# A change to a kernel

A Trainium2 kernel in raw Bass. Each change is traced through the code before it is run; then its result is given, and at the end why.

## The inputs

From the reference program:

~~~python
D_MODEL = 1024
BATCH = 1
SEQ = 256
DEPTH = 2
ATT_HEADS = 8
ATT_QK_DIM = 64
ATT_V_DIM = 2 * ATT_QK_DIM
ATT_QK_WIDTH = ATT_HEADS * 2 * ATT_QK_DIM
ATT_WIDTH = ATT_HEADS * ATT_V_DIM
ROPE_THETA = 10000.0
Q_BLOCK = 128
CONV_WIDTH = 1024
CONV_KERNEL = 31
DN_HEADS = 8
DN_HEAD_DIM = 128
DN_WIDTH = DN_HEADS * DN_HEAD_DIM
DN_SHORT_CONV = 4
DN_CHUNK = 64
N_BRANCHES = 3
RMS_EPS = 1e-6
LN_EPS = 1e-5
IN_WIDTHS = (ATT_QK_WIDTH, ATT_QK_WIDTH, ATT_WIDTH, ATT_WIDTH,
             2 * CONV_WIDTH, CONV_WIDTH,
             DN_WIDTH, DN_WIDTH, DN_WIDTH, DN_WIDTH, DN_HEADS, DN_HEADS,
             N_BRANCHES * D_MODEL)
IN_DIM = sum(IN_WIDTHS)
_first_inputs = first_inputs
_narrow_inputs = first_inputs
CTX_LEN = 256
GRID_W = 64
N_HEADS = 8
N_KV_HEADS = 2
KV_GROUP = N_HEADS // N_KV_HEADS
HEAD_DIM = 128
ATTN_WIDTH = N_HEADS * HEAD_DIM
KV_WIDTH = N_KV_HEADS * HEAD_DIM
ROPE_AXIS_DIM = HEAD_DIM // 2
HYENA_WIDTH = D_MODEL // 2
HYENA_PROJ = 3 * HYENA_WIDTH
def setup_inputs(seed=0):
    out = dict(first_inputs(seed))
    for name, value in second_inputs(seed + 1).items():
        if name != "x":
            out[name + "_2"] = value
    return out
def setup_inputs(seed=0):
    import zlib
    import numpy as np
    out = dict(_drawn_inputs(seed))
    spreads = {}
    factors = {'ctx_2': 5.777,
     'b_mod_2': 5.959,
     'norm_mix_2': 3.162,
     'q_norm_2': 8.0,
     'k_norm_2': 8.0,
     'conv_b_2': 8.0,
     'filt_b1_2': 3.381,
     'filt_b2_2': 4.342,
     'filt_freq_2': 6.013,
     'norm_ffn_2': 2.822}
    for name, (base, spread) in spreads.items():
        noise = np.random.default_rng([zlib.crc32(name.encode()), seed]).standard_normal(out[name].shape)
        drawn = base * np.exp(spread * noise) if base else spread * noise
        out[name] = jnp.asarray(drawn.astype(out[name].dtype))
    for name, factor in factors.items():
        out[name] = (out[name] * factor).astype(out[name].dtype)
    return out
~~~

## The kernel

This version passes the check below. Parts that the changes do not touch are left out, as marked.

~~~python
import math
import numpy as np
import concourse.bass as bass
from concourse import mybir
from contextlib import ExitStack
P = 128
D = 1024
KD = D // P
T = 256
NT = T // P
DEPTH = 2
HEADS = 8
QK_DIM = 64
CONV_K = 31
SHORT_K = 4
# ... lines 16 to 20 left out
N_MOD = 6
# ... lines 22 to 24 left out
TILES = 16
RING = 4
# ... lines 27 to 29 left out
MOD_COLS = 32
MOD_TILES = P // MOD_COLS
# ... lines 32 to 34 left out
def constants():
# ... lines 36 to 41 left out
    c["until"] = (i[:, None] <= i[None, :]) * 1.0
    c["later"] = np.where(i[:, None] <= i[None, :], 0.0, NEG)
    causal = np.where(i[:, None] >= i[None, :], 0.0, NEG)
    c["causal1"] = np.concatenate([np.zeros((P, P)), causal], 1)
    lv = []
    for s in (1, 2, 4, 8, 16, 32, 64):
# ... lines 48 to 60 stand in the diff
        rot2[d + 1, d] = -1.0
        rot2[d, d + 1] = 1.0
    c["rot2"] = rot2
    t = np.arange(T)
    half = P // 2
    inv2 = (10000.0 ** (-np.arange(0, half, 2, dtype=f) / half)).astype(np.float32)
    ang = np.concatenate([(t // 64)[:, None].astype(np.float32) * inv2,
                          (t % 64)[:, None].astype(np.float32) * inv2], 1).astype(f)
# ... lines 69 to 75 stand in the diff
    z = np.concatenate([tt, np.cos(fr * w), -np.sin(fr * w)], 1)
    c["zT"] = np.concatenate([z.T, np.zeros((P - 33, T))], 0)
    deltas = np.abs(np.linspace(math.log(1e-2) / 1.5, math.log(1e-2) / 0.3, HY))
    dec = np.exp(-tt * deltas)
# ... lines 80 to 85 left out
    c["dft_fwd"] = rows(np.concatenate([re, im_n], 1))
# ... lines 87 to 89 left out
    c["dft_bwd"] = rows(np.concatenate([bre, bim], 1))
    ire, iim = 2.0 * np.cos(ph.T) / N_FFT, -2.0 * np.sin(ph.T) / N_FFT
    ire[0] *= 0.5
    iim[0] = np.cos(math.pi * t) / N_FFT
    c["idft"] = rows(np.concatenate([ire, iim], 0))
    for name, v in (("eps6", 1e-6), ("eps5", 1e-5), ("half_pi", math.pi / 2)):
        c[name] = np.full((P, 1), v)
# ... lines 97 to 103 stand in the diff
EARLY = ("ident", "rot2")
PARAM_W = {"norm_w": DEPTH * KD, "attn_subln_w": DEPTH, "conv_dw_w": DEPTH * KD * CONV_K,
           "conv_dw_b": DEPTH * KD, "conv_ln_w": DEPTH * KD, "conv_ln_b": DEPTH * KD,
           "dn_conv_w": DEPTH * 24 * SHORT_K, "dn_a_log": DEPTH * HEADS, "dn_dt_bias": DEPTH * HEADS,
           "dn_norm_w": DEPTH, "final_norm_w": KD, "lam_qk": DEPTH * 4 * QK_DIM, "w_ba": DEPTH * KD * 16,
# ... lines 109 to 118 left out
CONST_AT, N_CONST = starts(CONST_W)
N_KEPT = CONST_AT["decay"]
# ... lines 121 to 140 left out
MOD_PARTS = [(0, 3), (3, 5), (5, 6)]
# ... lines 142 to 160 left out
    both = []
    for row, turn, out in zip(spread(rows, len(outs)), spread([None] + turns[:-1], len(outs)), outs):
        both += turn + row + [out]
    both = [x for x in both if x] + turns[-1:]
# ... lines 165 to 202 left out
        add = lambda name, a, b: out.extend((name, l, i) for i in range(a, b))
# ... lines 204 to 221 left out
        add = lambda name, a, b: out.extend((name, l, i) for i in range(a, b))
# ... lines 223 to 235 left out
        for half in range(FF_PARTS[l]):
# ... lines 237 to 246 left out
DRAINED, count = {}, 0
for x in ORDER:
    count += x[0] not in ("dn", "hy2") and x not in LAST_ADDS
    DRAINED[x] = count
TAKEN = [x for x in ORDER if x not in LAST_ADDS
         and (x[0] in ("ag", "c_out", "az", "a_out", "w_out", "oa", "oh", "w_out2", "down")
              or (x[0] in ("gu", "d_out") and x[2] % 2) or (x[0] == "cz" and x[2] >= EARLY_CZ))]
TAKE = {x: q for q, x in enumerate(TAKEN)}
# ... lines 255 to 270 left out
def piece_table():
# ... lines 272 to 289 left out
    for t, m, place, reader, at, own in pieces:
        before = (t // TILES - RING + 1) * TILES
# ... lines 292 to 316 left out
def build(nc, w_stream, params, fw4, pos, xT, ctxT, consts, out):
# ... lines 318 to 325 left out
    with ctx:
# ... lines 327 to 331 left out
        def sem(name):
            if name not in made:
                made[name] = ctx.enter_context(nc.semaphore(name))
            return made[name]
# ... lines 336 to 343 left out
        WB_HI = sb("wb_hi", PARAM_W["w_ba"], dt=F32R)
        WB_LO = prm_r[:, PARAM_AT["w_ba"]:PARAM_AT["w_ba"] + PARAM_W["w_ba"]]
# ... lines 346 to 348 left out
        HL = typed("HL", START["H"], KD, 2 * T)
        HH = sb("HH", KD, 2 * T, dt=F32R)
        rstd = sb("rstd", 2 * T)
        take = sb("take", 4, 2 * T)
        hn = sb("hn", 2048)
        at_buf = sb("at_buf", 3072)
        sq = at_buf[:, 1024:3072]
        big = sb("big", 15616)
# ... lines 357 to 376 left out
        pg = ctx.enter_context(nc.psum_tensor("pg", [P, 4, 512], F32))
        ps = ctx.enter_context(nc.psum_tensor("ps", [P, 4, 512], F32))
        ps_flat = ps[:, :, :].rearrange("p a b -> p (a b)")
        def C(name, at=0, n=None):
            a = CONST_AT[name] + at
            return cst[:, a:a + (n or CONST_W[name])]
        DECAY, DFT_BWD = hn[:, 0:NT * HY], hn[:, NT * HY:NT * (HY + N_FFT)]
        def PR(name, at=0, n=1):
            a = PARAM_AT[name] + at
            return prm[:, a:a + n]
        sc = PR("lam_qk", 0, KD * MOD_COLS).rearrange("p (a b) -> p a b", a=KD)
        ident, ones, eps6, eps5 = C("ident"), C("ones"), C("eps6"), C("eps5")
        tab = C("tab1").rearrange("p (a b) -> p a b", a=2)
# ... lines 390 to 393 left out
            return ap.unsqueeze(2).broadcast_to([P, ap.shape[1], n])
        QK = cut(big, 0, 16, T)
        V = cut(big, 4096, NT, D)
        U = cut(big, 6144, KD, CONV_K - 1 + T)
# ... lines 398 to 403 stand in the diff
        CVH, CVL = HH[:, :, T:2 * T], XL[:, :, T:2 * T]
        AOH, AOL = HH[:, :, T:2 * T], cut(big_r, 0, 16, T)
        MGH, MGL = HH[:, :, T:2 * T], HL[:, :, T:2 * T]
# ... lines 407 to 410 left out
        DT0, LT0, IN0, LM0, LM1, TT0, TM, XS = (cut(big, 2048 + j * PAIRS, PAIRS) for j in range(8))
        DT1, LT1, IN1 = (cut(at_buf, 1536 + j * PAIRS, PAIRS) for j in range(3))
        VB, UG, VN = (cut(big, 6144 + j * PAIRS, PAIRS) for j in (0, 1, 3))
        LM = [LM0, LM1]
        DGATE = cut(big, 4096, KD, T)
        KBG, KDEC, NW, S1, QG0, EXR0 = (cut(at_buf, j * 2 * P, 2, P) for j in range(6))
        TT1, QG1, EXR1 = cut(hn, 0, PAIRS), cut(hn, PAIRS, 2, P), cut(hn, PAIRS + 2 * P, 2, P)
# ... lines 418 to 421 left out
        BA_ROWS, BA_T = ps[0:16, 3, 0:T], rstd[0:16, 0:T]
# ... lines 423 to 453 left out
        YFT = sq.rearrange("p (a b) -> p a b", a=4)
# ... lines 455 to 460 left out
        NORM_USER = {1: ("ag", 1, 0), 3: ("k2", 0, 0), 4: ("gu", 0, 0), 5: ("k2", 1, 0), 6: ("gu", 1, 0)}
# ... lines 462 to 465 left out
        ROPE2 = [16, 21]
        IT2 = [[(h, s, b) for h in range(HEADS) for s in range(n) for b in range(NT)] for n in N_SEQ]
        IT2_BASE = [0, len(IT2[0])]
# ... lines 469 to 475 stand in the diff
        DK_FIRST = 22
        LAST_SILU = 16
        MGQ = H[:, :, T:2 * T]
# ... lines 479 to 485 left out
        def x_done(i, m=KD - 2):
            name, l = {1: ("w_out", 0), 2: ("w_out", 1), 4: ("w_out2", 0), 5: ("down", 0), 6: ("w_out2", 1), 7: ("down", 1)}[i]
            return TAKE[name, l, m + (KD * (FF_PARTS[l] - 1) if name == "down" else 0)] + 1
# ... lines 489 to 491 left out
        def _(sp):
# ... lines 493 to 499 left out
            first, after = slice(0, CONST_AT["tab1"]), slice(early.stop, N_KEPT)
            sp.dma_start(cst[:, first], consts[:, first]).then_inc(sem("tables"), 16)
            sp.dma_start(cst[:, after], consts[:, after]).then_inc(sem("tables"), 16)
# ... lines 503 to 510 left out
        def _(pool):
# ... lines 512 to 530 left out
            def drained(name, l, i):
                ahead(CHUNK[name, l, i])
                pool.wait_ge(sem("drained"), DRAINED[name, l, i])
            def zero_conv_pad():
                pool.memset(U[:, :, 0:CONV_K - 1], 0.0).then_inc(sem("conv_pad"), 1)
            def conv_gate(l):
                for m in range(KD):
                    a, g = taken("ag", l, 2 * m), taken("ag", l, 2 * m + 1)
                    drained("ag", l, 2 * m + 1)
                    pool.tensor_tensor(U[:, m, CONV_K - 1:], take[:, a, 0:T], take[:, g, 0:T], MUL)\
                        .then_inc(sem("take_used"), 2)
            def times_z(name, l, m, branch, high, low):
# ... lines 543 to 545 left out
                else:
                    drained(name, l, m)
# ... lines 548 to 550 left out
                pool.tensor_tensor(low[:, m, :], branch[:, m, :], high[:, m, :].bitcast(F32), SUB).then_inc(sem("take_used"), 1)
# ... lines 552 to 562 left out
            def merge(name, l, m, first):
                g, y = taken(name, l, 2 * m), taken(name, l, 2 * m + 1)
                drained(name, l, 2 * m + 1)
                if first:
                    pool.tensor_tensor(MG[:, m, :], take[:, g, 0:T], take[:, y, 0:T], MUL).then_inc(sem("take_used"), 2)
                else:
                    link(pool.tensor_tensor(take[:, y, 0:T], take[:, g, 0:T], take[:, y, 0:T], MUL))
                    pool.tensor_tensor(MG[:, m, :], MG[:, m, :], take[:, y, 0:T], ADD).then_inc(sem("take_used"), 2)
            def add_to_x(name, l, n, first=0):
                for m in range(KD):
                    if (name, l, first + m) in LAST_ADDS:
                        continue
                    drained(name, l, first + m)
                    pool.tensor_tensor(X[:, m, 0:n], X[:, m, 0:n], take[:, taken(name, l, first + m), 0:n], ADD)\
                        .then_inc(sem("take_used"), 1)
            for l in range(DEPTH):
                if l:
                    pool.wait_ge(sem("take_used"), x_done(l))
# ... lines 581 to 603 left out
                    pool.tensor_tensor(MG[:, m, :], MG[:, m, :], take[:, y, 0:T], ADD).then_inc(sem("take_used"), 1)
# ... lines 605 to 616 left out
                    pool.tensor_tensor(MG2[m][:, 0:n], take[:, g, 0:n], take[:, y, 0:n], MUL).then_inc(sem("take_used"), 2)
# ... lines 618 to 621 left out
                    pool.tensor_tensor(MG2[m][:, 0:n], MG2[m][:, 0:n], take[:, y, 0:n], ADD).then_inc(sem("take_used"), 2)
# ... lines 623 to 629 left out
                            .then_inc(sem("take_used"), 1)
                    add_to_x("down", l, n, KD * part)
        @block.scalar
        def _(act):
# ... lines 634 to 649 left out
            def drain(j, dst, func=ACT.Copy, n=T, scale=1.0):
                act.activation(dst, ready(j)[:, 0:n], func, scale=scale).then_inc(sem("drained"), 1)
            def to_take(name, l, i, func=ACT.Copy, n=T, scale=1.0):
                q = TAKE[name, l, i]
                ahead(CHUNK[name, l, i])
                if q >= 4:
                    act.wait_ge(sem("take_used"), q - 3)
                drain(CHUNK[name, l, i], take[:, q % 4, 0:n], func, n, scale)
            def by_tanh(l, i):
                q = TAKE["c_out", l, i]
                ahead(CHUNK["c_out", l, i])
                act.wait_ge(sem("take_used"), q - 3)
                act.activation(take[:, q % 4, 0:T], ready(CHUNK["c_out", l, i])[:, 0:T], ACT.Tanh, scale=0.5).then_inc(sem("half_tanh"), 1)
                act.wait_ge(sem("half_tanh"), KD * l + i // 2 + 1)
                act.activation(take[:, q % 4, 0:T], take[:, q % 4, 0:T], ACT.Copy, bias=0.5, scale=0.5).then_inc(sem("drained"), 1)
            def drain_fill(items):
                for name, l, i in items:
                    if name == "mod":
                        k = MODS * l + i
                        if k >= 2:
                            act.wait_ge(sem("drained"), DRAINED[MOD_TURNS[k - 2]])
                        act.activation(mod_rows[:, i % 2, :], ready(CHUNK[name, l, i]), ACT.Copy).then_inc(sem("drained"), 1)
# ... lines 672 to 701 left out
            def hyena_in(l, j):
                n, ns = N_TOK[l], N_SEQ[l]
                w = (l * 12 + j) * HY_TAPS
                act.activation((X0, X1, VX)[j // 4][:, j % 4, 0:n], ready(CHUNK["hy2", l, j])[:, 0:n], ACT.Identity,
                               bias=PR("conv_b", l * 12 + j), scale=PR("conv_w", w + 1)).then_inc(sem("hy_first"), 1)
# ... lines 707 to 709 left out
            def inverse_root(dst, sums, eps, scale, done):
                roots[0] += 1
                act.activation(dst, sums, ACT.Ln, bias=eps, scale=scale).then_inc(sem("log_root"), 1)
                act.wait_ge(sem("log_root"), roots[0])
                act.activation(dst, dst, ACT.Exp, scale=-0.5).then_inc(sem(done), 1)
            def norm_square(i, m):
# ... lines 716 to 721 left out
                elif i and m == KD - 1:
                    act.wait_ge(sem("x_last"), (1, 2, 4, 5, 6, 7).index(i) + 1)
                elif i:
                    act.wait_ge(sem("take_used"), x_done(i, m))
# ... lines 726 to 734 left out
            def updates(i, put):
                for m in range(KD + 2):
# ... lines 737 to 739 left out
                        ahead(CHUNK[LAST_OF[i]])
                    if m == KD + 1:
                        log_exp_tables()
# ... lines 743 to 748 stand in the diff
                for k in range(KD):
                    if k == KD // 2:
                        drain_fill(norm_mods(i, "after"))
                    act.wait_ge(sem("normed"), KD * (i - 3) + k + 1)
                    for s in range(n // T):
                        ins = act.activation(HH[:, k, s * T:(s + 1) * T], H[:, k, s * T:(s + 1) * T], ACT.Identity,
                                             bias=mod[:, l, 3 * which * KD + k, s:s + 1])
                    ins.then_inc(sem("h_high"), 1)
            def high_part(i, k):
                act.wait_ge(sem("h_whole"), KD * SPLIT_NORMS.index(i) + k + 1)
                act.activation(HH[:, k, 0:N_NORM[i]], H[:, k, 0:N_NORM[i]], ACT.Copy).then_inc(sem("h_high"), 1)
            def hn_square(src):
                a, b = src.shape[1], src.shape[2]
                act.activation(sq[:, 0:a * b].rearrange("p (a b) -> p a b", a=a), src, ACT.Square)\
                    .then_inc(sem("hn_sq"), 1)
            def hn_root(i, cols, scale, first=0):
# ... lines 765 to 776 left out
            def filter_spectrum(l, parts):
                for ft in parts:
                    act.wait_ge(sem("kf_ready"), 4 * l + ft + 1)
                    act.activation(KFT[:, ft, :], ps[:, KF_BANKS[ft % 2], :], ACT.Copy).then_inc(sem("kf_done"), 1)
            def attention_exp(l, it):
# ... lines 782 to 784 left out
                for m in range(2):
                    ins = act.activation(AT_S[:, i % 2, m * T:m * T + e], AT_S[:, i % 2, m * T:m * T + e], ACT.Exp,
                                         bias=at_m[:, i % 2, m:m + 1], accum_out=at_l[:, i % 2, m:m + 1])
                ins.then_inc(sem("att_exp"), 1)
            def attention_turned(l, it):
# ... lines 790 to 794 left out
                act.activation(AT_T[:, i % 2, 0:e], ps[:, 2, 0:e], ACT.Copy).then_inc(sem("att_turned"), 1)
            def delta_gates(l):
                act.wait_ge(sem("abs_a"), l + 1)
                act.activation(BETA, BA[:, :, 0:HEADS], ACT.Tanh, scale=0.5).then_inc(sem("beta"), 1)
                log_exp_tables()
                act.activation(B1, B1, ACT.Exp, scale=-1.0).then_inc(sem("exp_abs"), 1)
                act.wait_ge(sem("exp_abs"), l + 1)
                act.activation(B2, B1, ACT.Ln, bias=1.0).then_inc(sem("ln_abs"), 1)
                act.wait_ge(sem("ln_abs"), l + 1)
                act.activation(GC, B2, ACT.Exp, scale=-1.0).then_inc(sem("over_abs"), 1)
            def delta_decay(l):
                sums = ready(CHUNK["decay", l, 0])[:, 0:2 * HEADS].rearrange("p (c h) -> p c h", c=NT)
                act.activation(BEG, sums, ACT.Exp)
                act.activation(NGC, sums, ACT.Copy, scale=-1.0).then_inc(sem("drained"), 1)
            def delta_exps(l, u):
# ... lines 810 to 813 left out
                for p in range(4):
                    h, c = 2 * u + p // 2, p % 2
                    ins = act.activation(DT[:, p * P:(p + 1) * P], DT[:, p * P:(p + 1) * P], ACT.Exp,
                                         bias=NGC[:, c, h:h + 1])
                ins.then_inc(sem("d_exp"), 1)
                act.activation(EXRS[u % 2], sums[:, :, 1, :], ACT.Exp).then_inc(sem("d_exr"), 1)
            def delta_turned(l, u):
                act.wait_ge(sem("d_t0"), 4 * l + u + 1)
                act.activation(TM, ps[:, 0, :], ACT.Copy).then_inc(sem("d_tm"), 1)
            def delta(l, u):
# ... lines 824 to 827 left out
                for s in range(1, 7):
                    fill()
                    act.wait_ge(sem("d_x"), 6 * i + s)
                    act.activation(XS, ps[:, 1, :], ACT.Copy).then_inc(sem("d_xs"), 1)
# ... lines 832 to 837 left out
                for hh in range(2):
                    ins = act.activation(VN[:, hh * P:(hh + 1) * P], ps[:, 2, (2 + hh) * P:(3 + hh) * P], ACT.Copy,
                                         scale=BETA[:, 0, 2 * u + hh:2 * u + hh + 1])
# ... lines 841 to 843 left out
                act.activation(S1, ps[:, 3, 0:2 * P].rearrange("p (a b) -> p a b", a=2), ACT.Copy).then_inc(sem("d_s1"), 1)
                fill()
                act.wait_ge(sem("d_v1"), i + 1)
                for hh in range(2):
                    ins = act.activation(VN[:, (2 + hh) * P:(3 + hh) * P], ps[:, 1, hh * P:(hh + 1) * P], ACT.Copy,
                                         scale=BETA[:, 1, 2 * u + hh:2 * u + hh + 1])
# ... lines 850 to 854 left out
                act.activation(DN[:, 2 * u:2 * u + 2, :], ps[:, 3, :].rearrange("p (a b) -> p a b", a=2), ACT.Copy).then_inc(sem("d_out"), 1)
# ... lines 856 to 859 left out
            ahead(0, CHUNK["ag", 0, 1])
# ... lines 861 to 866 left out
            act.activation(WB_HI[:, :], PR("w_ba", 0, PARAM_W["w_ba"]), ACT.Copy).then_inc(sem("wb_high"), 1)
            for l in range(DEPTH):
                for m in range(KD):
                    to_take("ag", l, 2 * m)
# ... lines 871 to 876 stand in the diff
                        act.wait_ge(sem("ang"), 2)
                        act.activation(tab[:, 0, :], RR[:, 0, :], ACT.Sin).then_inc(sem("rope_table"), 1)
                    if l == 0 and m == 3:
                        act.wait_ge(sem("lam_dots"), 1)
                        act.activation(lam[:, 0:4], lam[:, 0:4], ACT.Exp).then_inc(sem("lam_exp"), 1)
                        act.activation(sc[:, :, 0:2], PR("c", 0, 2 * KD).rearrange("p (a b) -> p a b", a=KD), ACT.Silu)\
# ... lines 883 to 890 stand in the diff
                def half_root(norms, half):
                    hn_root(HN_BASE1(l) + norms[half], 1024, 1.0, 1024)
                for j in range(24):
                    if j in DQ_AT:
                        half_root(DQ_N, DQ_AT.index(j))
                    if j == LN_SQUARE:
                        act.wait_ge(sem("ln_centered"), l + 1)
# ... lines 898 to 903 stand in the diff
                    if j == 12:
                        act.wait_ge(sem("dn_silu"), 24 * l + 8)
                        act.activation(MGQ, DN[:, 0:8, :], ACT.Square).then_inc(sem("hn_sq"), 2)
                    if j == 18:
                        act.wait_ge(sem("dn_silu"), 24 * l + 16)
                        act.activation(sq.rearrange("p (a b) -> p a b", a=8), DN[:, 8:16, :], ACT.Square).then_inc(sem("hn_sq"), 2)
# ... lines 910 to 914 left out
                act.activation(EXA, PR("dn_a_log", l * HEADS, HEADS), ACT.Exp).then_inc(sem("exp_a"), 1)
# ... lines 916 to 921 left out
                for m in range(KD):
                    if m == KD // 2:
                        drain_fill([("cz", l, 2)])
                    act.activation(CV[:, m, :], CV[:, m, :], ACT.Silu, bias=PR("conv_ln_b", l * KD + m),
                                   scale=PR("conv_ln_w", l * KD + m)).then_inc(sem("ln_silu"), 1)
# ... lines 927 to 952 left out
                for m in range(KD):
# ... lines 954 to 957 left out
                    act.activation(DNH[:, m, :], DN[:, m, :], ACT.Copy).then_inc(sem("dn_high"), 1)
# ... lines 959 to 963 left out
                if l == DEPTH - 1:
                    act.dma_start(hn[:, :], consts[:, N_KEPT:]).then_inc(sem("filter_tables"), 16)
                def merged_high(m):
                    act.wait_ge(sem("take_used"), TAKE["d_out", l, 2 * m + 1] + 1)
                    act.activation(MGH[:, m, :], MG[:, m, :], ACT.Copy).then_inc(sem("mg_high"), 1)
# ... lines 969 to 990 left out
            def attention2_exp(i, s):
                n = 2 * T if s == 0 else T
                act.wait_ge(sem("a2_max"), i + 1)
                act.activation(AT_S[:, i % 2, 0:n], ps[:, i % 2, 0:n], ACT.Exp, bias=at_m[:, i % 2, 0:1],
                               scale=P ** -0.5, accum_out=at_l[:, i % 2, 0:1]).then_inc(sem("a2_exp"), 1)
            def attention2_turned(i, s):
# ... lines 997 to 1000 left out
                act.activation(AT_T[:, i % 2, 0:n], ps[:, 2, 0:n], ACT.Copy).then_inc(sem("a2_turned"), 1)
            def attention2_high(l, h):
                act.wait_ge(sem("a2_out"), IT2_BASE[l] + NT * N_SEQ[l] * (h + 1))
                act.activation(A2H[l][h], Q2_[:, h, 0:N_TOK[l]], ACT.Copy).then_inc(sem("a2_high"), 1)
            def gated(name, l, i, m, which):
                q = TAKE[name, l, i]
                ahead(CHUNK[name, l, i])
                act.wait_ge(sem("take_used"), q - 3)
                src = ready(CHUNK[name, l, i])
                for s in range(N_SEQ[l]):
                    ins = act.activation(take[:, q % 4, s * T:(s + 1) * T], src[:, s * T:(s + 1) * T], ACT.Copy,
                                         scale=mod[:, l, which * KD + m, s:s + 1])
                ins.then_inc(sem("drained"), 1)
# ... lines 1014 to 1021 left out
                act.wait_ge(sem("drained"), DRAINED["k2", l, 1])
# ... lines 1023 to 1028 left out
                        act.wait_ge(sem("drained"), DRAINED["q2", l, j])
# ... lines 1030 to 1055 left out
                    act.wait_ge(sem("take_used"), TAKE["oh", l, 2 * m + 1] + 1)
# ... lines 1057 to 1075 left out
                    act.wait_ge(sem("take_used"), TAKE["gu", l, 2 * i + 1] + 1)
# ... lines 1077 to 1096 left out
        def _(dve):
# ... lines 1098 to 1133 left out
            def low_part(i, k):
                n = N_NORM[i]
                dve.wait_ge(sem("h_high"), KD * SPLIT_NORMS.index(i) + k + 1)
# ... lines 1137 to 1177 left out
            def moved_low(i, k, l, which):
                dve.wait_ge(sem("h_high"), KD * SPLIT_NORMS.index(i) + k + 1)
# ... lines 1180 to 1184 left out
            def head_norm(i, dst, gain, pieces=1, first=0):
                a, b = dst.shape[1] // pieces, dst.shape[2]
                dve.wait_ge(sem("hn_rms"), i + 1)
                for q in range(pieces):
                    if q:
                        yield
                    r = (ps_flat if in_place(i) else hn)[:, first + q * a * b:first + (q + 1) * a * b]
# ... lines 1192 to 1194 left out
            def all_of(pieces):
                for piece in pieces:
                    pass
# ... lines 1198 to 1206 stand in the diff
                        w = (l * KD + k) * CONV_K + t
                        acc = ps[:, m // 2 % 2, c * T:(c + 1) * T]
# ... lines 1209 to 1215 stand in the diff
            def sconv(l, j):
                before = (24 * l + j) * (SHORT_K - 2)
                for t in range(1, SHORT_K):
                    for c in range(2):
# ... lines 1220 to 1223 left out
                        else:
                            dve.wait_ge(sem("sconv_step"), before + 2 * (t - 2) + c + 1)
                        ins = dve.scalar_tensor_tensor(DN[:, k, t:T], pg[:, CHUNK["dn", l, k] % 4, 0:T - t], PR("dn_conv_w", w),
# ... lines 1227 to 1253 left out
            def attention_out(l, it):
                i = 2 * HEADS * l + it
                dve.wait_ge(sem("att_o"), i + 1)
                dve.tensor_copy(QK[:, it // 2, (it % 2) * P:(it % 2 + 1) * P], ps[:, 3, 0:P]).then_inc(sem("att_out"), 1)
            def half_norm(l, norms, half, rows, gain):
                all_of(head_norm(HN_BASE1(l) + norms[half], DN[:, rows + 4 * half:rows + 4 * half + 4, :], gain, 1, 1024))
            def early_z(l, m):
                z = EARLY_Z[m % 2]
                dve.wait_ge(sem("ln_silu"), KD * l + m + 1)
                dve.wait_ge(sem("drained"), DRAINED["cz", l, m // 2 * 2 + 1])
# ... lines 1264 to 1267 left out
            def double_z(l, m):
                t = take[:, TAKE["cz", l, m] % 4, 0:T]
                dve.wait_ge(sem("drained"), DRAINED["cz", l, m])
# ... lines 1271 to 1277 left out
            def delta_decay(l):
                dve.wait_ge(sem("drained"), DRAINED["decay", l, 0])
                dve.tensor_scalar(BETA, BETA, 0.5, 0.5, MUL, ADD).then_inc(sem("gates_done"), 1)
                dve.wait_ge(sem("gates_done"), l + 1)
            def level(l, u, s):
                dve.tensor_tensor(LM[s % 2].rearrange("p (a b) -> p a b", a=4), LTS[u % 2].rearrange("p (a b) -> p a b", a=4),
                                  rep(C("levels", s * P, P), 4), MUL).then_inc(sem("d_lm"), 1)
# ... lines 1285 to 1287 left out
                    ins = dve.tensor_scalar(UG[:, p * P:(p + 1) * P], C("until"), G[:, c, h:h + 1], None, MUL)
                ins.then_inc(sem("d_until"), 1)
            q4 = lambda ap: ap.rearrange("p (a b) -> p a b", a=4)
            def pre_decay(l, u):
                dve.wait_ge(sem("d_ug"), 4 * l + u + 1)
                dve.tensor_tensor(q4(DTS[u % 2]), q4(ps[:, 0, :]), rep(C("later"), 4), ADD).then_inc(sem("d_dt"), 1)
# ... lines 1294 to 1305 left out
                link(dve.tensor_tensor(q4(TT), q4(LTS[u % 2]), rep(C("levels", 0, P), 4), MUL))
# ... lines 1307 to 1383 left out
            ahead(CHUNK["ag", 0, 0])
            dve.wait_ge(sem("wb_high"), 1)
            dve.tensor_tensor(WB_LO, PR("w_ba", 0, PARAM_W["w_ba"]), WB_HI[:, :].bitcast(F32), SUB).then_inc(sem("wb_low"), 1)
            link(dve.tensor_copy(POSF, ANGI))
            link(dve.tensor_scalar(RR[:, 1, :], POSF, C("inv1"), None, MUL))
            within_pi(POSF, RR[:, 1, :], T, RR[:, 2, :]).then_inc(sem("ang"), 1)
            within_pi(RR[:, 0, :], RR[:, 1, :], T, RR[:, 2, :], math.pi / 2).then_inc(sem("ang"), 1)
            lqp = RR[:, 1:3, :].rearrange("p a b -> p (a b)")[:, 0:4 * QK_DIM]
            lq = PR("lam_qk", 0, DEPTH * 4 * QK_DIM).rearrange("p (l a d) -> p l a d", a=4, d=QK_DIM)
            for l in range(DEPTH):
                for a in range(2):
                    link(dve.tensor_tensor(lqp[:, (2 * l + a) * QK_DIM:(2 * l + a + 1) * QK_DIM], lq[:, l, 2 * a, :], lq[:, l, 2 * a + 1, :], MUL))
            dve.tensor_reduce(lam[:, 0:4], lqp.rearrange("p (a d) -> p a d", a=4), AX.X, ADD).then_inc(sem("lam_dots"), 1)
# ... lines 1397 to 1403 stand in the diff
                dve.wait_ge(sem("rope_cos"), i + 1)
                dve.tensor_tensor(qk, cut(at_buf, 0, 2, T), turned, ADD).then_inc(sem("rope"), 1)
            def modulation(l, part):
                first, end = (x * KD for x in MOD_PARTS[part])
                dve.wait_ge(sem("drained"), DRAINED["modt", l, end * P // 512 - 1])
                bias = PR("b_mod", l * N_MOD * KD + first, end - first)
                ins = dve.tensor_tensor(mod[:, l, first:end, :], mod[:, l, first:end, :], wide(bias, 2), ADD)
                if part < 2:
                    link(ins)
                    gain = PR(("norm_mix", "norm_ffn")[part], l * KD, KD)
                    ins = dve.scalar_tensor_tensor(gains[:, part, :, :], mod[:, l, first + KD:first + 2 * KD, :], 1.0, wide(gain, 2), ADD, MUL)
                ins.then_inc(sem("mod_done"), 1)
            def filter_argument(l, k):
# ... lines 1417 to 1419 left out
                link(dve.tensor_scalar(F_ARG, ps[0:64, 1, 0:T], PR("filt_b", 3 * l + k)[0:64],
# ... lines 1421 to 1429 left out
            for l in range(DEPTH):
                if l:
                    norm(l, "norm_w", l * KD)
                for m in range(0, KD - 2, 2):
                    all_of(conv31(l, m))
                    if l == 0 and m == 2:
# ... lines 1436 to 1441 left out
                        dve.wait_ge(sem("rope_table"), 1)
# ... lines 1443 to 1448 left out
                for j in range(0, 24, 2):
# ... lines 1450 to 1452 left out
                    if j == LN_SQUARE:
                        dve.wait_ge(sem("ln_sq"), l + 1)
                        dve.tensor_reduce(rstd[:, T:2 * T], hn.rearrange("p (m t) -> p t m", m=KD), AX.X, ADD).then_inc(sem("ln_sq_added"), 1)
# ... lines 1456 to 1464 left out
                    if j == 16:
                        all_of(last)
                        dve.wait_ge(sem("conv_done"), KD * (l + 1))
# ... lines 1468 to 1470 left out
                dve.wait_ge(sem("tables"), 32)
# ... lines 1472 to 1497 left out
                dve.wait_ge(sem("drained"), DRAINED["dz", l, KD - 1])
# ... lines 1499 to 1634 left out
        def _(pe):
            at = {"tile": 0, "free": 0, "chunk": 0, "split": 0, "raw": False}
            def tile(n=1, split=False, low=True):
                t = at["tile"]
                at["tile"] += n
                load, off = divmod(t, TILES)
                if not split and (off == 0 or not at["raw"]):
                    pe.wait_ge(sem(f"weights{load % RING}"), 16 * (load // RING + 1))
                assert off + n <= TILES
                if t in PIECE_OF:
                    if low:
                        low_weights(t)
                    else:
                        pe.wait_ge(sem("high_ready"), PIECES.index(PIECE_OF[t]) + 1)
                if off + n == TILES:
                    at["free"] += 1
                at["raw"] = not split
                cols = slice(off * P, (off + n) * P)
                if not split:
                    return ring[:, load % RING, cols]
                place = at["split"] % HIGHS
                at["split"] += n
                return ring_hi[:, place * P:(place + n) * P], ring_lo[:, load % RING, cols]
# ... lines 1658 to 1673 left out
                        pe.wait_ge(sem("drained"), DRAINED[name, l, i])
            def parts(out, a, b, start, stop):
                first = pe.matmul(out, a[0], b[0], start=start, stop=False)
# ... lines 1677 to 1681 left out
            def chunk_parts(name, l, i, k, rhs, n, arrived=None):
# ... lines 1683 to 1686 left out
                for c in range(k):
# ... lines 1688 to 1690 left out
                    first = None
                    if is_split(name, l, i):
                        first, ins = parts(pg[:, j % 4, 0:n], tile(split=True), rhs(c), c == 0, c == k - 1)
                    elif name == "mod":
                        part = slice(c % MOD_TILES * MOD_COLS, (c % MOD_TILES + 1) * MOD_COLS)
# ... lines 1696 to 1738 left out
                pe.wait_ge(sem("drained"), DRAINED["mod", l, i])
# ... lines 1740 to 1777 left out
                            pe.wait_ge(sem("take_used"), TAKE[z, l, c] + 1)
# ... lines 1779 to 1833 left out
            def rot(i, table, qk):
                if i >= 2:
                    pe.wait_ge(sem("rope"), i - 1)
                pe.matmul(ps[:, 2 + i % 2, :], table, qk, start=True, stop=True).then_inc(sem("rot"), 1)
            def tokens_first(name, l, i, w, tt, n, freed=0):
# ... lines 1839 to 1842 left out
                for k in range(KD):
                    t = slice(tt * P, (tt + 1) * P)
                    first, ins = parts(pg[:, j % 4, 0:n], (HH[:, k, t], HL[:, k, t]), w[k], k == 0, k == KD - 1)
# ... lines 1846 to 1888 left out
            def delta_gates(l):
# ... lines 1890 to 1898 left out
                for k in range(KD):
                    a = slice((l * KD + k) * 16, (l * KD + k + 1) * 16)
                    first, ins = parts(BA_ROWS, (WB_HI[:, a], WB_LO[:, a]), (HH[:, k, 0:T], HL[:, k, 0:T]), k == 0, k == KD - 1)
# ... lines 1902 to 2023 left out
            for l in range(DEPTH):
                hx = parts_of(HH, HL, T)
                pair("ag", l, KD, hx, T, l)
                if l:
                    fill(norm_mods(l, "turns"))
                for i in range(2, 16):
# ... lines 2030 to 2052 stand in the diff
                        half_norm(l, DK_N, 0, sq.rearrange("p (a b) -> p a b", b=T))
                    if i == LN_MEAN:
                        pe.wait_ge(sem("ln_added"), l + 1)
                        pe.matmul(ps[:, 0, 0:T], ones, rstd[:, 0:T], start=True, stop=True).then_inc(sem("ln_mean"), 1)
# ... lines 2057 to 2118 left out
            for l in range(DEPTH):
# ... lines 2120 to 2124 left out
                def rot2(jj):
                    pe.wait_ge(sem("hn_done"), i + (1 if jj == 0 else 2 if jj < 3 else 3))
                    rot(ROPE2[l] + jj, C("rot2"), Q2_[:, 2 * jj - 2:2 * jj, 0:T] if jj else K2_[:, :, 0:T])
                for j in range(8):
# ... lines 2129 to 2133 left out
                    if j == 5:
                        pe.wait_ge(sem("hn_rms"), i + 1)
                        pe.wait_ge(sem("rope"), ROPE2[l] + 1)
# ... lines 2137 to 2139 left out
                for tt in range(4):
# ... lines 2141 to 2145 left out
                    if tt == 2:
                        pe.wait_ge(sem("rope"), ROPE2[l] + 3)
# ... lines 2148 to 2155 left out
                for k, items in enumerate(att2_fill(l)):
                    i = IT2_BASE[l] + k
                    if k < len(steps):
                        pe.wait_ge(sem("rope"), ROPE2[l] + 2 + steps[k][0] // 2)
                        attention2_scores(i, steps[k])
                    fill(items)
                    if k == LAG:
                        pe.wait_ge(sem("rope"), ROPE2[l] + 5)
# ... lines 2164 to 2218 left out
def lay_out(inp):
# ... lines 2220 to 2306 left out
    turned = lambda x: np.ascontiguousarray(x.reshape(T, KD, P).transpose(2, 1, 0))
# ... lines 2308 to 2328 left out
~~~

## The check

Each version is built for the chip and then run in the instruction-level simulator with its race detector on. The run must end, and the outputs must be finite and agree with the reference within bounds. A version can fail by a data race, a semaphore race, a deadlock, NaN or inf, wrong values, a read of memory that it has not written, or a refusal by the build. The simulator fills memory that was never written with NaN and refuses most reads of bytes that still belong to an earlier tile. The race detector takes semaphore waits and drains, with what follows from them, as order. Queue order serves between TensorE's matmuls and transposes, except in the row-tile case below; on another engine it does not order a compute instruction's write after an earlier compute instruction's read, whatever the distance. It also counts as data races, when nothing orders them, two engines on one PSUM bank and 32-partition quadrant, reads included; two matmuls from different row tiles of one tiling mode into one bank and quadrant; and two Pool instructions in which different Q7 cores both read or both write the same 16 partitions, the cores being counted from each operand's start partition. A wait on an engine's compute instruction covers its earlier compute instructions. Most reads of SBUF or PSUM bytes last written under another tensor's name are refused, padding included.

## Change 1, to the kernel above

~~~diff
--- before.py
+++ after.py
@@ -48,13 +48,7 @@
         lv.append(((i[:, None] // (2 * s) == i[None, :] // (2 * s))
                    & (i[:, None] % (2 * s) < s) & (i[None, :] % (2 * s) >= s)) * 1.0)
     c["levels"] = np.concatenate(lv, 1)
-    rot1 = np.zeros((P, P))
-    for d in range(P):
-        if d % QK_DIM < QK_DIM // 2:
-            rot1[d + QK_DIM // 2, d] = -1.0
-        else:
-            rot1[d - QK_DIM // 2, d] = 1.0
-    c["rot1"] = rot1
+    c["spare"] = np.zeros((P, P))
     c["tab1"] = np.zeros((P, 2 * T))
     rot2 = np.zeros((P, P))
     for d in range(0, P, 2):
@@ -69,7 +63,7 @@
     c["cos2"] = np.repeat(np.cos(ang).T, 2, 0)
     c["sin2"] = np.repeat(np.sin(ang).T, 2, 0)
     inv1 = 10000.0 ** (-np.arange(0, QK_DIM, 2, dtype=f) / QK_DIM)
-    c["inv1"] = np.tile(inv1, 4)[:, None]
+    c["inv1"] = np.concatenate([-inv1, inv1, -inv1, inv1])[:, None]
     tt = np.linspace(0.0, 1.0, T)[:, None]
     w = (TWO_PI / T) * np.arange(T)[:, None]
     fr = np.linspace(1e-4, 15, 16)[None, :]
@@ -97,7 +91,7 @@
     for name, v in (("lam_init", [0.8 - 0.6 * math.exp(-0.3 * l) for l in range(DEPTH)]),):
         c[name] = np.tile(np.array(v)[None], (P, 1))
     return c
-CONST_W = {"until": P, "later": P, "causal1": T, "levels": 7 * P, "rot1": P, "tab1": 2 * T,
+CONST_W = {"until": P, "later": P, "causal1": T, "levels": 7 * P, "spare": P, "tab1": 2 * T,
            "ident": P, "ones": P, "eps6": 1, "eps5": 1, "half_pi": 1, "lam_init": DEPTH, "inv1": 1, "sel": 2,
            "rot2": P, "cos2": T, "sin2": T, "zT": T, "dft_fwd": NT * N_FFT, "idft": 4 * T,
            "decay": NT * HY, "dft_bwd": NT * N_FFT}
@@ -398,6 +392,7 @@
         DN = cut(big, 8432, 24, T)
         CV = X[:, :, T:2 * T]
         MG = H[:, :, T:2 * T]
+        QK_TURNED = [hn[:, :], sq]
         AT_S = cut(at_buf, 0, 2, 2 * T)
         AT_A = cut(at_buf, 1024, 2, 2 * T)
         AT_T = cut(at_buf, 2048, 2, 2 * T)
@@ -469,7 +464,9 @@
         HIGH_AT = [[NT * n * (h + 1) + LAG + 1 for h in range(HEADS - 1)] for n in N_SEQ]
         DQ_N, DK_N, ATT_N, DO_N = (0, 1), (2, 3), 4, 5
         ROPES_V = 4
+        TURNS_DN = (1, 2, 5, 6)
         CONV_EARLY = 12
+        CONV_STEPS = 2 * (CONV_K - 1) + (KD - 2) * (CONV_K - 2)
         LN_MEAN = 20
         LN_SQUARE = 22
         DQ_AT = (15, 18)
@@ -743,6 +740,26 @@
                     if m >= 2:
                         norm_square(i, m - 2)
                 norm_root(i)
+            def turn_qk(l, half):
+                act.wait_ge(sem("drained"), DRAINED["qk", l, 8 * half + 7])
+                for a, b in ((0, 32), (32, 0), (64, 96), (96, 64)):
+                    act.dma_start(QK_TURNED[half][a:a + 32, :], big[b:b + 32, 2048 * half:2048 * (half + 1)])\
+                        .then_inc(sem(f"qk_turned{half}"), 16)
+            def turned_to_psum(l, jj):
+                i = 8 * l + jj
+                act.wait_ge(sem(f"qk_turned{jj // 4}"), 64 * (l + 1))
+                if i >= 2:
+                    act.wait_ge(sem("rope"), i - 1)
+                act.activation(ps[:, 2 + i % 2, :], QK_TURNED[jj // 4][:, jj % 4 * 2 * T:(jj % 4 + 1) * 2 * T], ACT.Copy)\
+                    .then_inc(sem("turned"), 1)
+            def conv_first(l, m):
+                act.wait_ge(sem("take_used"), TAKE["ag", l, 2 * m + 3] + 1)
+                act.wait_ge(sem("conv_pad"), l + 1)
+                if m >= 4:
+                    act.wait_ge(sem("conv_done"), KD * l + m - 2)
+                for k in (m, m + 1):
+                    act.activation(ps[:, m // 2 % 2, (k - m) * T:(k - m + 1) * T], U[:, k, 0:T], ACT.Identity,
+                                   bias=PR("conv_dw_b", l * KD + k), scale=PR("conv_dw_w", (l * KD + k) * CONV_K)).then_inc(sem("conv_first"), 1)
             def modulate(i, l, which):
                 n = N_NORM[i]
                 act.wait_ge(sem("mod_done"), len(MOD_PARTS) * l + which + 1)
@@ -871,6 +888,8 @@
                     to_take("ag", l, 2 * m + 1, ACT.Sigmoid)
                     if l and m == 0:
                         drain_fill(norm_mods(l, "turns"))
+                    if m == 5:
+                        conv_first(l, 2)
                     if l == 0 and m == 1:
                         act.wait_ge(sem("ang"), 1)
                         act.activation(tab[:, 1, :], POSF, ACT.Sin)
@@ -883,8 +902,17 @@
                             .then_inc(sem("silu_c"), 1)
                 for j in range(16):
                     drain(CHUNK["qk", l, j], QK[:, j, :])
+                    if j in (4, 10):
+                        conv_first(l, 4 if j == 4 else 6)
+                    if j == 8:
+                        turn_qk(l, 0)
                 for j in range(8):
                     drain(CHUNK["v", l, j], V[:, j % 2, (j // 2) * T:(j // 2 + 1) * T])
+                    if j == 0:
+                        turn_qk(l, 1)
+                    if j in (3, 5):
+                        turned_to_psum(l, j - 3)
+                        turned_to_psum(l, j - 2)
                 def dn_silu(j):
                     act.wait_ge(sem("sconv"), 24 * l + j + 1)
                     act.activation(DN[:, j, :], DN[:, j, :], ACT.Silu).then_inc(sem("dn_silu"), 1)
@@ -898,6 +926,8 @@
                         act.activation(hn.rearrange("p (a b) -> p a b", a=KD), CV, ACT.Square).then_inc(sem("ln_sq"), 1)
                     act.activation(DN[:, j, :], ready(CHUNK["dn", l, j])[:, 0:T], ACT.Copy,
                                    scale=PR("dn_conv_w", (24 * l + j) * SHORT_K + SHORT_K - 1)).then_inc(sem("dn_first"), 1)
+                    if j in TURNS_DN:
+                        turned_to_psum(l, ROPES_V + TURNS_DN.index(j))
                     if j % 2 and 1 < j < LAST_SILU + 3:
                         dn_silu(j - 3)
                         dn_silu(j - 2)
@@ -1198,9 +1228,10 @@
             def conv31(l, m):
                 dve.wait_ge(sem("take_used"), TAKE["ag", l, 2 * m + 3] + 1)
                 dve.wait_ge(sem("conv_pad"), l + 1)
-                before = (l * KD + m) * (CONV_K - 1)
-                for t in range(CONV_K):
-                    if t:
+                before = l * CONV_STEPS + (2 * (CONV_K - 1) + (m - 2) * (CONV_K - 2) if m else 0)
+                first = 1 if m else 0
+                for t in range(first, CONV_K):
+                    if t > first:
                         yield
                     for c in range(2):
                         k = m + c
@@ -1209,7 +1240,10 @@
                         if t == 0:
                             ins = dve.tensor_scalar(acc, U[:, k, 0:T], PR("conv_dw_w", w), PR("conv_dw_b", l * KD + k), MUL, ADD)
                         else:
-                            dve.wait_ge(sem("conv_step"), before + 2 * (t - 1) + c + 1)
+                            if t == first:
+                                dve.wait_ge(sem("conv_first"), (KD - 2) * l + m)
+                            else:
+                                dve.wait_ge(sem("conv_step"), before + 2 * (t - 1 - first) + c + 1)
                             ins = dve.scalar_tensor_tensor(acc if t < CONV_K - 1 else CV[:, k, :], U[:, k, t:t + T],
                                                            PR("conv_dw_w", w), acc, MUL, ADD)
                         ins.then_inc(sem("conv_step" if t < CONV_K - 1 else "conv_done"), 1)
@@ -1397,7 +1431,10 @@
             def rope(i, qk, cos, sin):
                 if i:
                     dve.wait_ge(sem("rope"), i)
-                dve.wait_ge(sem("rot"), i + 1)
+                if i < ROPE2[0]:
+                    dve.wait_ge(sem("turned"), i + 1)
+                else:
+                    dve.wait_ge(sem("rot"), i + 1 - ROPE2[0])
                 dve.tensor_tensor(cut(at_buf, 0, 2, T), qk, rep(cos, 2), MUL).then_inc(sem("rope_cos"), 1)
                 turned = ps[:, 2 + i % 2, :].rearrange("p (a b) -> p a b", a=2)
                 link(dve.tensor_tensor(turned, turned, rep(sin, 2), MUL))
@@ -2030,23 +2067,12 @@
                     chunk("ag", l, i, KD, hx, T)
                 for i in range(16):
                     chunk("qk", l, i, KD, hx, T)
-                rot1 = lambda jj: rot(8 * l + jj, C("rot1"), QK[:, 2 * jj:2 * jj + 2, :])
                 for part in range(4):
                     freed = at["free"]
                     w = [tile(2, split=True) for k in range(KD)]
                     for tt in range(NT):
                         tokens_first("v", l, 2 * part + tt, w, tt, T, freed if tt == 0 else 0)
-                    if part == 1:
-                        pe.wait_ge(sem("drained"), DRAINED["qk", l, 15])
-                        if l == 0:
-                            pe.wait_ge(sem("rope_table"), 1)
-                            pe.wait_ge(sem("tables"), 32)
-                    if part in (1, 2):
-                        rot1(2 * part - 2)
-                        rot1(2 * part - 1)
                 for i in range(24):
-                    if i in (1, 2, 5, 6):
-                        rot1(ROPES_V + (1, 2, 5, 6).index(i))
                     if i in DQ_AT:
                         half_norm(l, DQ_N, DQ_AT.index(i), MGQ)
                     if i == DK_FIRST:
~~~

### Trace

1. Hunks in order.
 - Constants: `rot1` becomes a zero `spare` of the same width, so offsets stay. `inv1` becomes signed in groups of 32.
 - `QK_TURNED = [hn[:, :], sq]`: two [128, 2048] areas, `sq` being `at_buf[:, 1024:3072]`.
 - `TURNS_DN` and `CONV_STEPS` are added.
 - ACT gains `turn_qk` (four DMAs per half, sems `qk_turned0/1`), `turned_to_psum` (ps banks 2, 3, sem `turned`) and `conv_first` (ps banks 0, 1, sem `conv_first`).
 - Calls go into the ag, qk, v and dn loops of ACT.
 - `conv31` skips tap 0 for m of 2 and above.
 - `rope` waits on `turned` for i < 16 and otherwise on `rot` minus 16.
 - PE loses the `rot1` matmuls and waits on `drained`, `rope_table` and `tables`.

2. Is the rotation the same? Old: turned[d] is -qk[d+32] for d%64 < 32, else qk[d-32]. New: the DMA pairs (0,32), (32,0), (64,96), (96,64) give the unsigned swap. The table is built from `POSF*inv1`; with rows 0-31 negative the sine is negated there, and sin(pi/2 - x) leaves the cosine unchanged. The product `turned*sin` is therefore identical. `within_pi` now receives negative angles; its body is left out, and whether its reduction is symmetric cannot be seen. `inv1` has no other printed reader.

3. Half bounds. QK is `cut(big, 0, 16, T)`, so half 0 is columns 0-2047 (chunks 0-7) and half 1 is 2048-4095. `turned_to_psum` for jj takes columns (jj%4)*512 to +512, which are chunks 2jj and 2jj+1. They match `QK[:, 2*jj:2*jj+2, :]`. The first half waits for chunk 7 in `drained`, issued after chunk 8; the second waits for chunk 15. A wait on ACT's own completion count is a real wait, so the DMA does not pass the drain.

4. DMA semaphores. Each half gets 4 x 16 = 64 per layer, and the wait is 64*(l+1). Could partial counts of several DMAs meet it? The Trainium skill's page on DMA warns that DMAs sharing a semaphore can fill each other's counts; here the wait asks for the total of all four, and the next layer's DMAs are issued by ACT after it has passed that wait. That closes it. Thirty-two partitions, 8 KiB rows, SBUF to SBUF from ACT: legal, few descriptors.

5. Could rope overwrite QK while a DMA still reads it? Rope jj waits `turned` i+1, which ACT raises after the whole half's count. Closed.

6. `hn` as destination. In layer 0, should RR or POSF lie in `hn` or `sq` (their place is left out), ACT's reads of them precede its own `drained` wait, which covers them, and DVE's scratch use ends in `lam_dots`, awaited at m == 3. In layer 1 the earlier delta and head-norm users precede X and the norm, on which chunk qk depends. Next writer: the `hn` square at j = 22. ACT has then waited `rope` >= 8l+6 for i = 8l+7, and those ropes waited `turned`, so the reads for jj 0 to 3 are covered. Closed.

7. `sq` as destination. Rope's cosine product uses `at_buf` 0-511, clear of 1024-3071. The next printed writer is the square at j = 18 after `dn_silu` 24l+16, ACT's own count, covering its reads for jj 4 to 7 at dn j = 1, 2, 5, 6. AT_A and AT_T belong to attention, after the ropes. Closed.

8. Banks 2 and 3. Writing i waits `rope` >= i-1, that is rope i-2 complete, the previous user of that bank. First trip, i = 0 and 1: no wait. Middle, i = 8: rope >= 7; i = 9: rope >= 8, already true. Layer 0's attention and delta in these banks are behind layer 1's input. DVE works on the other bank meanwhile. ACT writes fp32, 512 columns, one bank: legal. ACT issues 0-3 in V and 4-7 in dn, so `turned` counts 1-16 in order.

9. `rot` now counts only phase two. Rope 16 waits rot 1; rope 21 waits rot 6. PE issues 16-20 and 21-25, one increment each. Sound. PE's `rot` for i = 16 waits rope >= 15, still reached.

10. Conv banks. `conv_first(l,2)` writes bank 1 while DVE is on bank 0 with m = 0. For m = 4 (bank 0) it waits conv_done 8l+2, both m = 0 outputs; for m = 6 (bank 1) 8l+4, both m = 2 outputs. DVE is then on the other bank. Bank 1's previous-layer users precede the pool's gate counted by `TAKE["ag", l, 7]`. No collision on the printed lines.

11. Conv counts. m = 0: taps 0-29 give 60 steps. m = 2: before = 60, taps 1-29 give 58; m = 4: before = 60 + 2*29 = 118; m = 6: 176, ending at 234. `CONV_STEPS` = 60 + 6*29 = 234. At t = 2 the wait is before + 2*0 + c + 1, the t = 1 step. `conv_first` waits are 6l+2, 6l+4, 6l+6, matching two per call. Tap 0 uses weight index (l*KD+k)*31 with the bias: the same value. U's pad is awaited by `conv_pad`.

12. Deadlock in conv? `conv_first(l,2)` at ag m = 5 needs the gate for pair 3, drained at m = 3. At qk j = 4 ACT waits for conv 0, which needs no qk chunk. At j = 10 it waits for conv 2; DVE then needs conv_first 2 (given) and, in layer 0 after conv 2, `rope_table`, given in the ag loop. Closed.

13. Deadlock in ropes? At v j = 5 ACT waits rope >= 8l+1, needing turned 8l+1, issued at v j = 3. In dn, ACT at j = 5 runs `turned_to_psum` for jj 6, then `dn_silu(2)` and `(3)`, and at j = 6 jj 7. If DVE roped 7 before sconv 2 and 3, it would hang. DVE's rope places (lines 1450-1464) are left out; the printed lines show no such order.

14. Removed `tables` wait on PE. PE may read `until` for the decay sums. DVE still has `dve.wait_ge(sem("tables"), 32)` before the delta part, and PE's later inputs come through DVE; the exact gate producer is left out. `ident` and `ones` lie between `tab1` and `rot2`, the early slice. The removed `qk` and `rope_table` waits served only the removed matmuls, as far as printed.

15. Weighing. No printed line breaks an order, a count or a legal operand. Remaining doubts are `within_pi` on negatives, the rope places in DVE's dn loop, and the table order on PE. The riskiest new access is the ACT write to ps banks 2 and 3, closed by `act.wait_ge(sem("rope"), i - 1)`. The forecast is a pass.

Verdict before the run: it passes the check (chance of passing: 77 in 100).

### Result

The version passed the check. It also gave the right result on a Trainium2 chip.

## Why change 1 passed

A near version failed with a data race:

~~~text
PsumBankConflict: PSUM bank conflict (core 0): DVE READ(ps) and the earlier Activation WRITE(ps) both use PSUM bank 5, partitions 0-31, and nothing orders them: the earlier instruction is Activation instruction #52 and engine DVE is only synchronized with Activation instructions through #51.
Prior Instruction I-1919 : ACT Activation out=[dt.float32@ps_set+768:[[2048, 128], [1, 256]]] in=[dt.float32@big_set+7002:[[15616, 128], [1, 256]], dt.float32@prm_set+517:[[2220, 128], [1, 1]], dt.float32@prm_set+111:[[2220, 128], [1, 1]], 0] func=ActivationFunctionType.Identity  update:S[conv_first]++1
[cut]
~~~

From that version to this one (the hunks that bear on the fault; 11 others are left out):

~~~diff
--- before.py
+++ after.py
@@ -1225,5 +1242,5 @@
                         else:
                             if t == first:
-                                dve.wait_ge(sem("conv_first"), (KD - 2) * l + k - 1)
+                                dve.wait_ge(sem("conv_first"), (KD - 2) * l + m)
                             else:
                                 dve.wait_ge(sem("conv_step"), before + 2 * (t - 1 - first) + c + 1)
~~~

The riskiest place is the hand-over of a convolution bank from ACT to DVE. `conv_first` makes two activations into one bank, `ps[:, m // 2 % 2, (k - m) * T:(k - m + 1) * T]`, each raising `conv_first` by one. DVE's first tap for channel m touches only the lower half, but bank and quadrant decide, not address. The check states that rule and the Trainium skill's page on PSUM gives it as a hardware error.

This version waits `(KD - 2) * l + m` before both channels' first taps: counts 2, 4 and 6 in layer 0, so both writes have finished.

The near version waited `(KD - 2) * l + k - 1`. In layer 0, m = 2, that is 1 for k = 2 and 2 for k = 3. The first DVE tap could start with the second activation still writing. The message shows this: the ACT write is at `ps_set+768`, the upper half of ps bank 1, with weight column 111 = 18 + 3*31 and bias 517 = 514 + 3, so k = 3. DVE is synchronized only through #51, and the write is #52. The DVE reader's line is cut; likely it is the t = 1 tap for k = 2.

The turned Q/K path holds by `act.wait_ge(sem("rope"), i - 1)` and the full count of 64 per layer.

The trace in hindsight. The forecast was right. Step 11 holds the deciding line, "6l+2, 6l+4, 6l+6, matching two per call", but treats it as a count. Step 10 compares only the bank's earlier users and the other bank; neither asks whether both writes of a pair must finish before DVE's first tap. Step 15 named banks 2 and 3 as the riskiest access instead. The pass settles, for this check, the doubts over `within_pi` on negative angles, the place of the ropes in DVE's dn loop, and the `tables` order on PE; steps 2, 13 and 14 left these on left-out lines, as did parts of 6 and 8.

To carry over. When one engine fills two halves of a PSUM bank with two increments and another engine takes over, check that the first wait covers both writes, since conflicts count by bank and quadrant, not by address.
